# A change to a kernel

A Trainium2 kernel in Tile. Each change is traced through the code before it is run; then its result is given, and at the end why.

## The inputs

From the reference program:

~~~python
D_MODEL = 1024
BATCH = 1
SEQ = 1024
DEPTH = 1
DEC_BATCH = 1
DEC_SEQ = 32
PAST_LEN = 512
CHUNK = 64
N_META = 16
Q_BLOCK = 128
SB_HEADS = 8
SB_HEAD_DIM = 64
SB_WIDTH = SB_HEADS * SB_HEAD_DIM
HG_HEADS = 4
HG_HEAD_DIM = 128
HG_WIDTH = HG_HEADS * HG_HEAD_DIM
D_FF = 2816
EPS = 1e-6
IN_SPLITS = [SB_WIDTH, SB_WIDTH, SB_WIDTH, HG_WIDTH, HG_WIDTH, HG_WIDTH, HG_WIDTH, D_MODEL, D_MODEL]
N_IN = sum(IN_SPLITS)
kernel_name = 'streaming_stickbreak_hgrn2_macaron'
_drawn_inputs = setup_inputs
def setup_inputs(seed: int = 0) -> dict:
    key = jax.random.key(seed)
    ks = jax.random.split(key, 32)
    nrm = lambda k, s, sc: jax.random.normal(k, s, jnp.float32) * sc
    gain = lambda k, s: 1.0 + 0.02 * jax.random.normal(k, s, jnp.float32)
    L_cache = N_META + PAST_LEN
    return {
        'x_prompt': nrm(ks[0], (BATCH, SEQ, D_MODEL), 1.0),
        'x_sample': nrm(ks[1], (DEC_BATCH, DEC_SEQ, D_MODEL), 1.0),
        'cache_sb_k': nrm(ks[2], (DEPTH, DEC_BATCH, L_cache, SB_HEADS, SB_HEAD_DIM), 1.0),
        'cache_sb_v': nrm(ks[3], (DEPTH, DEC_BATCH, L_cache, SB_HEADS, SB_HEAD_DIM), 1.0),
        'state_hgrn': nrm(ks[4], (DEPTH, DEC_BATCH, HG_HEADS, HG_HEAD_DIM, HG_HEAD_DIM), 0.5),
        'meta_tokens': nrm(ks[5], (N_META, D_MODEL), 1.0),
        'ffn1_norm': gain(ks[6], (DEPTH, D_MODEL)),
        'ffn1_w_gate': nrm(ks[7], (DEPTH, D_MODEL, D_FF), D_MODEL ** -0.5),
        'ffn1_w_up': nrm(ks[8], (DEPTH, D_MODEL, D_FF), D_MODEL ** -0.5),
        'ffn1_w_down': nrm(ks[9], (DEPTH, D_FF, D_MODEL), D_FF ** -0.5),
        'mix_norm': gain(ks[10], (DEPTH, D_MODEL)),
        'w_in': nrm(ks[11], (DEPTH, D_MODEL, N_IN), D_MODEL ** -0.5),
        'b_gate': nrm(ks[12], (DEPTH, 2 * D_MODEL), 0.02),
        'hg_lb_logits': nrm(ks[13], (DEPTH + 1, HG_WIDTH), 0.1),
        'hg_out_norm': gain(ks[14], (DEPTH, HG_WIDTH)),
        'w_branch_a': nrm(ks[15], (DEPTH, SB_WIDTH, D_MODEL), SB_WIDTH ** -0.5),
        'w_branch_b': nrm(ks[16], (DEPTH, HG_WIDTH, D_MODEL), HG_WIDTH ** -0.5),
        'w_out': nrm(ks[17], (DEPTH, D_MODEL, D_MODEL), D_MODEL ** -0.5),
        'ffn2_norm': gain(ks[18], (DEPTH, D_MODEL)),
        'ffn2_w_gate': nrm(ks[19], (DEPTH, D_MODEL, D_FF), D_MODEL ** -0.5),
        'ffn2_w_up': nrm(ks[20], (DEPTH, D_MODEL, D_FF), D_MODEL ** -0.5),
        'ffn2_w_down': nrm(ks[21], (DEPTH, D_FF, D_MODEL), D_FF ** -0.5),
        'final_norm': gain(ks[22], (D_MODEL,)),
    }
def setup_inputs(seed=0):
    import zlib
    import numpy as np
    out = dict(_drawn_inputs(seed))
    spreads = {}
    factors = {'ffn1_norm': 5.47,
     'b_gate': 22.554,
     'hg_out_norm': 64.0,
     'ffn2_norm': 8.0,
     'final_norm': 7.965,
     'cache_sb_k': 8.0,
     'cache_sb_v': 6.738}
    for name, (base, spread) in spreads.items():
        noise = np.random.default_rng([zlib.crc32(name.encode()), seed]).standard_normal(out[name].shape)
        drawn = base * np.exp(spread * noise) if base else spread * noise
        out[name] = __import__('jax').numpy.asarray(drawn.astype(out[name].dtype))
    for name, factor in factors.items():
        out[name] = (out[name] * factor).astype(out[name].dtype)
    return out
~~~

## The kernel

This version passes the check below. Parts that the changes do not touch are left out, as marked.

~~~python
from contextlib import ExitStack
import numpy as np
import concourse.bass as bass
import concourse.tile as tile
from concourse import mybir
from concourse._compat import with_exitstack
F32 = mybir.dt.float32
F32R = mybir.dt.float32r
BF16 = mybir.dt.bfloat16
AF = mybir.ActivationFunctionType
ALU = mybir.AluOpType
AX = mybir.AxisListType
P = 128
D = 1024
KC = D // P
N_META = 16
SEQ = 1024
NS = 32
T = N_META + SEQ + NS
# ... lines 20 to 23 left out
QW = T // 4
# ... lines 25 to 29 left out
FC = D_FF // P
# ... lines 31 to 51 left out
        same = (s[:, None] // (2 * L)) == (s[None, :] // (2 * L))
# ... lines 53 to 55 left out
    masks.append(np.eye(BL, dtype=np.float32))
# ... lines 57 to 66 left out
def tile_encoder_step(ctx, tc, x_prompt, x_sample, cache_k, cache_v, state_hgrn, meta_tokens,
# ... lines 68 to 72 left out
    V, A, G = nc.vector, nc.scalar, nc.gpsimd
    class InOrder:
        on, last = False, None
        def queue(self, made):
            if self.on:
                if self.last is not None:
                    tc.add_manual_dep(made.ins, self.last.name, order, reason="order")
# ... lines 80 to 97 left out
    base = ctx.enter_context(tc.tile_pool(name="base", bufs=1))
    wp = ctx.enter_context(tc.tile_pool(name="wp", bufs=3))
    banks = {}
    def psum(kind):
        if "pool" in banks:
            banks.pop("pool").__exit__(None, None, None)
        if kind is not None:
            banks["pool"] = tc.tile_pool(name=kind, bufs=1, space=bass.MemoryType.PSUM)
            banks["of"] = banks["pool"].__enter__()
    dram = ctx.enter_context(tc.tile_pool(name="dram", bufs=1, space=bass.MemoryType.DRAM))
    psum("singles")
    rot = [0]
    def bank(tag=None, rotate=False):
        if rotate:
            tag = ("mm", "z", "mm", "z", "tr", "z", "o", "z")[rot[0] % 8]
            rot[0] += 1
        return banks["of"].tile([P, 512], F32, tag=tag, name=f"ps_{tag}", bufs=BANKS[tag])
    def two_banks(tag):
        return banks["of"].tile([P, 2, 512], F32, tag=tag, name=tag, bufs=2 if tag == "pu" else 1)
# ... lines 117 to 124 left out
    gains = base.tile([P, 3, KC], F32, name="gains")
# ... lines 126 to 133 left out
    class Wide:
        def __init__(self, tag, dt):
            self.tiles = [base.tile([P, KC, max(n, SLOTS[j] * QW // 2)], dt, tag=f"{tag}{j}", name=f"{tag}{j}")
                          for j, (_, n) in enumerate(TT)]
# ... lines 138 to 144 left out
    def planned(made, last):
        tc.add_manual_dep(made.ins, last.ins.name, order, reason="order")
    def weights(parts, own=None, raw=None, behind=None, later=None):
        n = 0
        if raw is None:
            raw = wp.tile([P, D], F32, tag="raw", name="raw", bufs=2)
        for src, k in parts:
            m = src.shape[-1]
            dst = raw[:, n:n + k * m]
            if k > 1:
                nc.sync.dma_start(dst.rearrange("p (k m) -> p k m", k=k),
                                  src.rearrange("(k p) m -> p k m", p=P))
            else:
                nc.sync.dma_start(dst, src)
            n += k * m
        if own is None:
            hi = wp.tile([P, D], F32R, tag="whi", name="whi")
            lo = wp.tile([P, D], F32R, tag="wlo", name="wlo")
        else:
            hi, lo = own()
        made = A.activation(hi, raw, AF.Copy)
        if behind is not None:
            planned(made, behind)
        made = V.tensor_tensor(lo, raw, hi.bitcast(F32), op=ALU.subtract)
        if later is not None:
            planned(made, later)
        return hi, lo
    mark = [None]
    def products(ps, n, terms):
        last = len(terms) - 1
        for j, (wh, wl, xh, xl) in enumerate(terms):
            PE.matmul(ps[:, :n], wh, xh, start=(j == 0), stop=False)
            PE.matmul(ps[:, :n], wh, xl, start=False, stop=False)
            mark[0] = PE.matmul(ps[:, :n], wl, xh, start=False, stop=(j == last)).ins
    def ktile(w, k):
        return w[:, k * P:(k + 1) * P]
    def split(dst_h, dst_l, src):
        A.activation(dst_h, src, AF.Copy)
        V.tensor_tensor(dst_l, src, dst_h.bitcast(F32), op=ALU.subtract)
    width = [TW]
    homes = {"junk": ("ms", 1), "diag": ("ys", 1)}
    def temp(pool, tag, bufs=2):
        tag, bufs = homes.get(tag, (tag, bufs))
        return pool.tile([P, width[0]], F32, tag=tag, name=f"t_{tag}", bufs=bufs)
    def normalise(pool, srcs, xh, xl, j, R, t0, n):
        s = slice(t0, t0 + n)
        for k in range(KC):
            g = gains[:, j, k:k + 1]
            A.activation(xh[:, k, s], srcs[k], AF.Copy, scale=g)
# ... lines 194 to 196 left out
        for first, last, eng in ((0, 5, G), (5, KC, V)):
# ... lines 198 to 203 left out
            tots.append(tot)
        def finish():
            ps = bank(rotate=True)
# ... lines 207 to 209 left out
        waiting.append(finish)
    waiting = []
# ... lines 212 to 214 left out
    def scale_rows(pool, ps, R, t0, n, eng=G):
        s = slice(t0, t0 + n)
        ms = pool.tile([P, width[0]], F32, tag="ms", name="ms", bufs=1)[:, :n]
        y = pool.tile([P, width[0]], F32, tag="ys", name="ys", bufs=1)[:, :n]
# ... lines 219 to 225 left out
    def chunks(acc, t0, n):
        return [acc[:, k, t0:t0 + n] for k in range(KC)]
    def silu(out, in_):
        if table["name"] != "silu_and_others":
            functions("silu_and_others")
        act(out, in_, AF.Silu)
    x1_dram = dram.tile([P, KC, T], F32, name="x1_dram")
    gate_dram = dram.tile([16, P, T], F32, name="gate_dram")
    x0_dram = dram.tile([P, KC, T], F32, name="x0_dram")
    x2_dram = dram.tile([P, KC, T], F32, name="x2_dram")
    mid_dram = [dram.tile([FC // 2, P, 2, 7, 2, qw], F32, name=f"mid{j}_dram") for j, qw in enumerate((QW, QW2))]
# ... lines 237 to 247 left out
    def slots(tag, j, dt, n=None, qw=QW):
        n = SLOTS[j] if n is None else n
        return base.tile([P, n, 4, qw], dt, tag=f"{tag}{j}", name=f"{tag}{j}s")
    def product(ps, w, x, first):
        wh, wl = w
        xh, xl = x
        n = xh.shape[-1]
        for k in range(4):
            for j, (a, b) in enumerate(((wh, xh), (wh, xl), (wl, xh))):
                mark[0] = PE.matmul(ps[:, :n], ktile(a, k), b[:, k, :], start=(first and k == 0 and j == 0),
                                    stop=(k == 3 and j == 2), skip_group_check=True).ins
    class Seven:
        def __init__(self, pool, t0, qw, w_gate, w_up, mids, tags, homes):
            self.pool, self.t0, self.qw, self.w_gate, self.w_up, self.tags = pool, t0, qw, w_gate, w_up, tags
            self.mids, self.homes = mids, homes
            self.B, self.X, self.ahead = {}, {}, {}
            self.gs, self.later, self.groups = [], [], 0
# ... lines 265 to 268 left out
        def where(self, g, th, b):
            c = self.t0 + (2 * b + th) * self.qw
            return g[:, c:c + self.qw]
        def send(self, i, gs):
            def part(c, th):
                return gs[c][:, self.t0:].rearrange("p (b t n) -> p b t n", b=2, t=2)[:, :, th]
            def away(name, v, left=None, right=None):
                def work():
                    if left is not None:
                        V.tensor_tensor(v, left, right, op=ALU.subtract)
                    at = self.stages.pop(0) if i == FC // 2 - 1 else ("R", "st")[len(self.later) % 2]
                    shape = [P, 2, 2, self.qw]
                    if at == "R":
                        st = base.tile(shape, F32R, tag="R", name="st")
                    elif at == "st":
# ... lines 284 to 286 left out
                    split(st[:, :, 0], st[:, :, 1], v)
                    nc.gpsimd.dma_start(self.mids[i, :, :, NAMES.index(name)], st.bitcast(F32))
                self.later.append(work)
            b11, b12, b21, b22 = (part(c, th) for c in range(2) for th in range(2))
            away("B11", b11)
            away("T1", b11, b12, b11)
            away("B21", b21)
            away("T3", b12, b22, b12)
            away("B22", b22)
            away("T2", b22, b22, b11)
            away("T4", b21, b21, b22)
        def tick(self):
            self.groups += 1
            if self.later and self.groups % 2:
                self.later.pop(0)()
        def block(self, w, c):
            return weights([(w[0][:, c * P:(c + 1) * P], KC)])
        def plain(self, cs, step=lambda q, j: None):
            qw, where = self.qw, self.where
            ws = {c: self.ahead.pop(c, None) or [self.block(w, c) for w in (self.w_gate, self.w_up)] for c in cs}
# ... lines 307 to 326 stand in the diff
        def spare(self):
            return [self.tile("raw2", [P, D], F32R) for _ in range(2)]
        def hilo(self, raw, n):
            h = wp.tile([P, D], F32R, tag="whi", name="whi")
            l = wp.tile([P, D], F32R, tag="wlo", name="wlo")
            split(h[:, :n], l[:, :n], raw)
            return [(h[:, x:x + 512], l[:, x:x + 512]) for x in range(0, n, 512)]
        def unit(self, w, i, gs, gate):
            qw, where, hilo, X = self.qw, self.where, self.hilo, self.X
            raws = []
            for x in range(2):
                raw = self.tile("raw2", [P, D]) if x else wp.tile([P, D], F32, tag="raw", name="raw", bufs=2)
                c = 2 * i + x
                nc.sync.dma_start(raw.rearrange("p (k m) -> p k m", k=KC),
                                  w[0][:, c * P:(c + 1) * P].rearrange("(k p) m -> p k m", p=P))
                raws.append(raw)
            a11, a12, a21, a22 = (r[:, x:x + 512] for r in raws for x in (0, 512))
            A11, A12 = hilo(raws[0], D)
            sa = self.tile("S", [P, D])
# ... lines 346 to 349 left out
            sb = self.tile("S", [P, D])
# ... lines 351 to 354 left out
            def out(c, th, b, part, ps):
                to = where(gs[c], th, b)
                if gate:
                    if part is not None:
                        V.tensor_tensor(to, part, ps[:, :qw], op=ALU.add)
                    silu(to, ps[:, :qw] if part is None else to)
                else:
                    if part is not None:
                        V.tensor_tensor(part, part, ps[:, :qw], op=ALU.add)
                    V.tensor_tensor(to, ps[:, :qw] if part is None else part, to, op=ALU.mult)
            parts = [self.tile("s", [P, 4, qw]) for b in range(2)]
            x, y, z = {}, {}, {}
            def first(b):
                x[b] = bank(rotate=True)
                product(x[b], A11, X["B11", b], True)
                A.activation(parts[b][:, 0], x[b][:, :qw], AF.Copy)
            def second(b):
                z[b] = bank(rotate=True)
                product(z[b], A12, X["B21", b], True)
                out(0, 0, b, parts[b][:, 0], z[b])
            def third(b):
                product(x[b], S2, X["T2", b], False)
                A.activation(parts[b][:, 1], x[b][:, :qw], AF.Copy)
            def fourth(b):
                y[b] = bank(rotate=True)
                product(y[b], S1, X["T1", b], True)
                A.activation(parts[b][:, 2], y[b][:, :qw], AF.Copy)
            def fifth(b):
                product(x[b], S3, X["T3", b], False)
                out(1, 1, b, parts[b][:, 2], x[b])
            def sixth(b):
                product(y[b], S4, X["B22", b], False)
                out(0, 1, b, parts[b][:, 1], y[b])
            def seventh(b):
                product(x[b], A22, X["T4", b], False)
                out(1, 0, b, None, x[b])
            steps = first, second, third, fourth, fifth, sixth, seventh
            if i == FC // 2 - 1 and not gate:
                for b in range(2):
                    for step in steps:
                        step(b)
            else:
                for step in steps:
                    for b in range(2):
                        step(b)
                    self.tick()
        def rest(self):
            for i in range(1, FC // 2):
                gs = [self.tile("g", [P, T]) for _ in range(2)]
                self.unit(self.w_gate, i, gs, True)
                self.unit(self.w_up, i, gs, False)
                while self.later:
                    self.later.pop(0)()
                self.send(i, gs)
        class Home:
            def __init__(self, ff, i):
                self.ff, self.i, self.at = ff, i, {}
            def load(self, b):
                ff, j = self.ff, self.i % 3
                tag, n = ((("xh0", 6), ("xh1", 6)), (("xl0", 6), ("xl1", 6)), (("xh2", 4), ("xl2", 4)))[j][b]
                t = base.tile([P, n, 2, ff.qw], F32R, tag=tag, name=f"u_{tag}")
                nc.sync.dma_start(t.bitcast(F32), ff.mids[self.i, :, b, 0:n])
                for x in range(n):
                    self.at[NAMES[x], b] = t[:, x]
            def load_rest(self):
                ff, j = self.ff, self.i % 3
                x = 6 if j < 2 else 4
                for tag, bufs in ff.homes[j]:
                    t = ff.pool.tile([P, 2, 2, ff.qw], F32R, tag=tag, name=f"u_{tag}", bufs=bufs)
                    nc.sync.dma_start(t.bitcast(F32), ff.mids[self.i, :, :, x])
# ... lines 425 to 433 left out
        def lanes(self, w, which, own=None):
            raw = wp.tile([P, D], F32, tag="raw", name="raw", bufs=2)
# ... lines 436 to 441 left out
            else:
                for l, (k, m) in enumerate(which):
# ... lines 444 to 447 left out
            ah, al = [self.tile(own[0] if own else "g", [P, 3, 2, P], F32R) for _ in range(2)]
            split(ah[:, 0], al[:, 0], a11)
            split(ah[:, 1], al[:, 1], a12)
            split(ah[:, 2], al[:, 2], a22)
            s = self.tile("S", [P, 4, 2, P])
# ... lines 453 to 456 left out
            if own and own[1]:
                sh, sl = [self.tile(own[1], [P, 4, 2, P], F32R) for _ in range(2)]
            else:
                sh = wp.tile([P, 4, 2, P], F32R, tag="whi", name="whi")
                sl = wp.tile([P, 4, 2, P], F32R, tag="wlo", name="wlo")
            split(sh, sl, s)
            out = {name: (ah[:, x], al[:, x]) for x, name in enumerate(("A11", "A12", "A22"))}
            out.update({name: (sh[:, x], sl[:, x]) for x, name in enumerate(("S3", "S2", "S1", "S4"))})
            return out
        def down(self, w, resid, final, after, early):
            qw, last = self.qw, FC // 2 - 1
            accs = [slots("acc", j, F32, None, qw) for j in range(3)]
            self.acc = acc = [accs[m // 3][:, m % 3] for m in range(KC)]
            begun = set()
            class Job:
                def __init__(job, units, mp, b=None):
                    job.units, job.mp, job.b, job.done = units, mp, b, None
                def tile(job, tag):
                    return two_banks(tag) if job.b is None else bank("o" if tag == "pf" else "z")
                def at(job, ps):
                    return ps[:, :, :qw] if job.b is None else ps[:, :qw]
                def product(job, ps, a, x, first):
                    for b in range(2) if job.b is None else (job.b,):
                        to = ps[:, b, :qw] if job.b is None else ps[:, :qw]
                        for u, (unit, W, lane) in enumerate(job.units):
                            (wh, wl), v = W[a], unit.at[x, b]
                            for j, (p, q) in enumerate(((wh, 0), (wh, 1), (wl, 0))):
                                mark[0] = PE.matmul(to, p[:, lane], v[:, q], start=(first and u == 0 and j == 0),
                                                    stop=(u == len(job.units) - 1 and j == 2),
                                                    skip_group_check=True).ins
                def out(job, mh, th, ps):
                    m = 2 * job.mp + mh
                    if job.b is None:
                        to = acc[m].rearrange("p (b t) n -> p b t n", b=2)[:, :, th]
                    else:
                        to = acc[m][:, 2 * job.b + th]
                    if (m, th, job.b) in begun or (m, th, None) in begun or (m, th, 0) in begun and job.b is None:
                        V.scalar_tensor_tensor(to, job.at(ps), 0.5, to, op0=ALU.mult, op1=ALU.add)
                    else:
                        begun.add((m, th, job.b))
                        A.activation(to, job.at(ps), AF.Copy, scale=0.5)
                def p1(job):
                    job.v = job.tile("pv")
                    job.product(job.v, "A11", "B11", True)
                    job.u = job.tile("pu")
                    A.activation(job.at(job.u), job.at(job.v), AF.Copy)
                def p2(job):
                    job.f = job.tile("pf")
                    job.product(job.f, "S3", "T3", True)
                    job.out(1, 1, job.f)
                def p3(job):
                    job.product(job.v, "A12", "B21", False)
                    job.out(0, 0, job.v)
                def p4(job):
                    job.product(job.u, "S2", "T2", False)
                    job.out(1, 0, job.u)
                def p5(job):
                    job.product(job.f, "A22", "T4", False)
                    job.out(1, 0, job.f)
                def p6(job):
                    job.product(job.u, "S1", "T1", False)
                    job.out(1, 1, job.u)
                def p7(job):
                    job.product(job.u, "S4", "B22", False)
                    job.out(0, 1, job.u)
            def run(jobs):
                queue, count = [], [0]
                def step(product):
                    product()
                    count[0] += 1
                    if queue and count[0] % 5 == 0:
                        queue.pop(0)()
                before = None
                for job in jobs:
                    step(job.p1)
                    if before:
                        step(before.p6)
                    step(job.p2)
                    step(job.p4 if job.done == "end" else job.p3)
                    if before:
                        step(before.p7)
                        if before.done:
                            queue += before.done()
                    step(job.p3 if job.done == "end" else job.p4)
                    if job.done == "end":
                        step(job.p6)
                    step(job.p5)
# ... lines 544 to 550 left out
            def add_residual(m):
                r = self.tile("s", [P, 4, qw])
                nc.sync.dma_start(r.rearrange("p q n -> p (q n)"), resid[:, m, self.t0:])
                V.tensor_tensor(acc[m], acc[m], r, op=ALU.add)
            def sends(n):
                for _ in range(n):
# ... lines 557 to 601 left out
    with tc.tile_pool(name="f1", bufs=2) as pool:
        ff = Seven(pool, 0, QW, ffn1_w_gate, ffn1_w_up, mid_dram[0],
                   dict(g=("g", 4), s=("s", 2), S=("S", 2), raw2=("raw2", 2)),
                   ((("xe2", 1),), (("xe3", 1),), (("xe0", 1), ("xe1", 1), ("st", 1))))
        B, X = ff.B, ff.X
        def f32s(tag, bufs=2):
            return pool.tile([P, 4, QW], F32, tag=tag, name=tag, bufs=bufs)
        def extra(j, dt):
            return pool.tile([P, 4, QW], dt, tag=f"xe{j}", name=f"xe{j}", bufs=1)
# ... lines 611 to 616 left out
        ODD = QW - 2 * P
# ... lines 618 to 621 left out
        rows, raws = [], {}
        def row_tiles(q):
            tag, n = (("g", 4), ("g", 4), ("raw2", 2), ("S", 2))[q]
            for h in range(2):
                xt = pool.tile([P, D], F32, tag=tag, name="xt", bufs=n)
                load(xt, 0, q * QW + h * P, P)
                rows.append(xt)
        def raw_weights(c):
            raws[c] = []
            for w in (ffn1_w_gate, ffn1_w_up):
                raw = wp.tile([P, D], F32, tag="raw", name="raw", bufs=2)
                nc.sync.dma_start(raw.rearrange("p (k m) -> p k m", k=KC),
                                  w[0][:, c * P:(c + 1) * P].rearrange("(k p) m -> p k m", p=P))
                raws[c].append(raw)
        row_tiles(0)
        for x in range(4):
            load(odds, 32 * x, x * QW + 2 * P, ODD)
# ... lines 639 to 645 left out
        R = base.tile([P, T], F32, tag="R", name="R")
        functions("silu_and_others")
        junk = pool.tile([P, 4, QW], F32, tag="xe2", name="junk", bufs=1).rearrange("p k t -> p (k t)")
        junk = junk.bitcast(BF16)[:, :D]
        latest = [None]
        def warm(n, ps):
            for _ in range(n):
                PE.matmul(ps, busy[:, :P], busy[:, P:P + 512], start=True, stop=True)
        def scales(tiles, eng, behind=None):
            m = len(tiles)
            ss = pool.tile([P, 3, 4], F32, tag="ss", name="ss", bufs=4)
            for j, xt in enumerate(tiles):
                latest[0] = A.activation(junk, xt, AF.Square, accum_out=ss[:, 0, j:j + 1])
                if behind is not None:
                    planned(latest[0], behind)
# ... lines 661 to 663 left out
            eng.tensor_tensor(r1, y, y, op=ALU.mult)
            eng.tensor_tensor(ms, ms, r1, op=ALU.mult)
            eng.tensor_scalar(ms, ms, -0.5, 1.5, op0=ALU.mult, op1=ALU.add)
            eng.tensor_tensor(r1, y, ms, op=ALU.mult)
            return [r1[:, j:j + 1] for j in range(m)]
        diags = {}
        def diagonal(q, r1, odd, eng):
            diag = diags[q] = temp(pool, "diag")
            for h in range(2):
                eng.tensor_scalar(diag[:, h * P:(h + 1) * P], ident, r1[h], None, op0=ALU.mult)
            p = slice(32 * q, 32 * q + ODD)
            return eng.tensor_scalar(diag[p, 2 * P:QW], ident[p, p], odd[p], None, op0=ALU.mult)
        def spread(q, before=0):
            diag = diags.pop(q)
            ps = bank(rotate=True)
            warm(before, ps)
            for h in range(2):
                c = slice(h * P, (h + 1) * P)
                PE.matmul(ps[:, c], ones, diag[:, c], start=True, stop=True)
            p, c = slice(32 * q, 32 * q + ODD), slice(2 * P, QW)
            PE.matmul(ps[:, c], ones[p], diag[p, c], start=True, stop=True)
            latest[0] = A.activation(R[:, q * QW:(q + 1) * QW], ps[:, :QW], AF.Copy)
        hi, lo = ([slots(tag, j, F32R) for j in range(3)] for tag in ("xh", "xl"))
        def kept(x):
            return hi[x // 3][:, x % 3], lo[x // 3][:, x % 3]
        B.update({key: kept(x) for x, key in enumerate(PLACES)})
        plain = [slots("acc", j, F32, 3) for j in range(2)]
        last = [extra(j, F32) for j in range(2)]
        def value(kh, th, b):
            return last[b] if (kh, th) == (1, 0) else plain[b][:, {(0, 0): 0, (0, 1): 1, (1, 1): 2}[kh, th]]
        def turn(q, k, ps, hs):
            ks = slice(k * P, (k + 1) * P)
            for h in hs:
                if h < 2:
                    PE.transpose(ps[:, h * P:(h + 1) * P], rows[2 * q + h][:, ks], ident)
                else:
                    p = slice(32 * q, 32 * q + ODD)
                    PE.transpose(ps[:, 2 * P:QW], odds[p, ks], ident[p, p])
        def scaled(q, k, ps, v):
            return V.scalar_tensor_tensor(v, ps[:, :QW], gains[:, 0, k:k + 1], R[:, q * QW:(q + 1) * QW],
                                          op0=ALU.mult, op1=ALU.mult)
        def columns(q, kh):
            b, th = divmod(q, 2)
            x0 = f32s("s")
            v = value(kh, th, b)
            for k in range(4):
                ps = bank(rotate=True)
                turn(q, 4 * kh + k, ps, range(3))
                A.activation(x0[:, k], ps[:, :QW], AF.Copy)
                scaled(q, 4 * kh + k, ps, v[:, k])
            nc.sync.dma_start(x0_dram[:, 4 * kh:4 * kh + 4, q * QW:(q + 1) * QW], x0)
            split(*B[kh, th, b], v)
        def first_columns():
            x0s = [f32s("s") for _ in range(2)]
            pss = [bank(rotate=True) for _ in range(KC - 1)]
            warm(18, pss[-1])
            for k in range(KC - 1):
                turn(0, k, pss[k], (0,))
            for k in range(KC - 1):
                turn(0, k, pss[k], (1, 2))
                if k < 3:
                    V.tensor_copy(x0s[0][:, k], pss[k][:, :QW])
            spread(0, 6)
            copied = latest[0]
            pss.append(bank(rotate=True))
            turn(0, KC - 1, pss[-1], range(3))
            for kh in range(2):
                v, (h, l) = value(kh, 0, 0), B[kh, 0, 0]
                for k in range(4):
# ... lines 733 to 743 stand in the diff
            v11, v12, v21, v22 = (value(*x, b) for x in ((0, 0), (0, 1), (1, 0), (1, 1)))
            t1, t2, t4, t3 = f32s("S"), f32s("S"), f32s("s"), f32s("s")
            V.tensor_tensor(t1, v12, v11, op=ALU.subtract)
            V.tensor_tensor(t2, v22, t1, op=ALU.subtract)
            V.tensor_tensor(t4, v21, t2, op=ALU.subtract)
            V.tensor_tensor(t3, v22, v12, op=ALU.subtract)
            free = slots("acc", b, F32R)
            if b == 0:
                X["T1", b] = extra(2, F32R), extra(0, F32R)
                X["T2", b] = free[:, 0], free[:, 1]
                X["T3", b] = free[:, 2], extra(3, F32R)
            else:
                X["T1", b] = free[:, 0], free[:, 1]
                X["T2", b] = free[:, 2], extra(1, F32R)
            split(*X["T1", b], t1)
            split(*X["T2", b], t2)
            if b == 1:
                free = slots("acc", 2, F32R)
                X["T3", b] = free[:, 0], free[:, 1]
            split(*X["T3", b], t3)
            X["T4", b] = B[0, 1, b]
            X["B11", b], X["B21", b], X["B22", b] = B[0, 0, b], B[1, 0, b], B[1, 1, b]
            if b == 0:
                split(*X["T4", b], t4)
            else:
                ff.t4 = t4
        PE.on = True
        r = scales([rows[0], odds, rows[1]], V)
        odd = r[1]
        wsq = [weights([], None, raws[0][0], latest[0], diagonal(0, [r[0], r[2]], odd, V))]
        first_columns()
        diagonal(1, scales(rows[2:4], G, latest[0]), odd, G)
        up1 = slots("acc", 2, F32R)
        own = lambda: [up1[:, x].rearrange("p k t -> p (k t)")[:, :D] for x in range(2)]
        ff.ahead.update({0: wsq, 1: [weights([], own if x else None, raw, latest[0])
                                     for x, raw in enumerate(raws[1])]})
        def step(q, j):
            if q < 3:
                if j == 3:
                    spread(q + 1)
                    if q < 2:
                        diagonal(q + 2, scales(rows[2 * q + 4:2 * q + 6], G, latest[0]), odd, G)
                elif j in (4, 5):
                    columns(q + 1, j - 4)
            if (q, j) in ((2, 6), (3, 1)):
                sums(q - 2)
        ff.plain((0, 1), step)
        PE.on, PE.last = False, None
        split(*X["T4", 1], ff.t4)
        constants()
        ff.rest()
        fed = {}
        homes.update(sq=("S", 2))
        def early1():
            fed["w"] = weights([(w_in[0][:, COL_ZF:COL_ZF + P], KC)])
        def after1(b):
            if "R" not in fed:
                fed.update(xh=big("xh", F32R), xl=big("xl", F32R), R=base.tile([P, T], F32, tag="R", name="R"))
            flat = [a.rearrange("p q n -> p (q n)") for a in ff.acc]
            for t0, n in TT[1:] if b else TT[:1]:
                for m in range(KC):
                    nc.sync.dma_start(x1_dram[:, m, t0:t0 + n], flat[m][:, t0:t0 + n])
                normalise(pool, [a[:, t0:t0 + n] for a in flat], fed["xh"], fed["xl"], 1, fed["R"], t0, n)
            return []
        ff.down(ffn1_w_down, x0_dram, "natural_log_exp_and_others", after1, early1)
# ... lines 809 to 813 left out
        def project(col, evac, tiles=TT):
            project_all([(col, evac)], tiles)
        def project_all(units, tiles=TT, rotate=False, between=None, ahead=()):
            ws = list(ahead) + [weights([(w_in[0][:, col:col + P], KC)]) for col, _ in units[len(ahead):]]
            pending = []
            for t0, n in tiles:
                for (wh, wl), (_, evac) in zip(ws, units):
                    ps = bank("mm", rotate=rotate)
                    products(ps, n, [(ktile(wh, k), ktile(wl, k), xh[:, k, t0:t0 + n], xl[:, k, t0:t0 + n])
                                     for k in range(KC)])
# ... lines 824 to 826 left out
                    if later:
                        pending.append(later)
# ... lines 829 to 833 left out
        def zf_unit(h):
            def evac(ps, t0, n):
                z = oab[:, h, t0:t0 + n]
                V.tensor_tensor(z, ps[:, :n], R[:, t0:t0 + n], op=ALU.mult)
                raw_gates.append(z)
# ... lines 839 to 845 left out
        PE.on = True
        project_all([zf_unit(h) for h in range(3)], TT, True, lambda: waiting and waiting.pop(0)(),
                    [fed["w"]])
        PE.on, PE.last = False, None
# ... lines 850 to 861 left out
    with tc.tile_pool(name="hg", bufs=1) as pool:
# ... lines 863 to 894 left out
        def head_units(h):
            qs, ivs, ims = heads.setdefault(h, ([], [], []))
            def evac_q(ps, t0, n):
                q = pool.tile([P, GW], F32, tag="q", name="q", bufs=4)
                V.tensor_tensor(q[:, :n], ps[:, :n], R[:, t0:t0 + n], op=ALU.mult)
                qs.append(q)
            project(COL_QH + h * P, evac_q, TD)
            def evac_i(ps, t0, n):
                ih = pool.tile([P, TW], F32, tag="ih", name="ih", bufs=2)
                V.tensor_tensor(ih[:, :n], ps[:, :n], R[:, t0:t0 + n], op=ALU.mult)
                def rows():
                    pt = bank("tr")
# ... lines 907 to 913 left out
                    A.activation(iv[:, :npr * P], pt[:, :npr * P], AF.Copy)
                    ivs.append(iv)
                    if n != GW:
                        im = pool.tile([NS, P], F32, tag="im", name="im", bufs=3)
                        A.activation(im[:w], pt[:w, 3 * P:], AF.Copy)
                        ims.append(im)
                return rows
            project(COL_IH + h * P, evac_i)
        def decays(f, kg, q, r0, wr, wf):
# ... lines 923 to 929 left out
            A.activation(mv[:, :, 0], kv[:, :, 0], AF.Copy)
            V.tensor_tensor(ov[:, :, 0], qv[:, :, 0], fv[:, :, 0], op=ALU.mult)
            A.activation(ov[:, :, 1], kv[:, :, 1], AF.Copy)
# ... lines 933 to 935 left out
            for L in (1, 2, 4, 8, 16, 32):
# ... lines 937 to 945 left out
                A.activation(nv[:, :, 1:3, :], ov[:, :, 1:3, :], AF.Copy)
# ... lines 947 to 957 left out
                ms.append(m)
# ... lines 959 to 968 left out
            A.activation(kv[:, :, 1, :], ov[:, :, 1, :], AF.Copy)
            V.tensor_tensor(qv[:, :, 1, :], mv[:, :, 1, :], pv[:, :, 0:1].to_broadcast([P, k, L]), op=ALU.mult)
            A.activation(qv[:, :, 0, :], ov[:, :, 0, :], AF.Copy)
# ... lines 972 to 976 left out
            if wr > wf:
                m, prod = tail
                a, b, i = slice(wf, wf + 16), slice(wf + 16, wr), wf // 16
                V.tensor_scalar(kd[:, r0 + wf:r0 + wf + 16], m[:, a], prod[:, i + 1:i + 2], None, op0=ALU.mult)
                A.activation(kd[:, r0 + wf + 16:r0 + wr], other[:, b], AF.Copy)
                V.tensor_scalar(qe[:, b], m[:, b], prod[:, i:i + 1], None, op0=ALU.mult)
                A.activation(qe[:, a], other[:, a], AF.Copy)
# ... lines 984 to 988 left out
        for h in range(HG):
            qs, ivs, ims = heads.pop(h)
            S = None
            for g, (t0, n) in enumerate(TT):
# ... lines 993 to 1056 left out
                    return pool.tile([P, P], F32, tag="S", name="S", bufs=4)
# ... lines 1058 to 1105 left out
    tc.add_manual_dep(V.tensor_copy(causalb, causal).ins, mark[0].name, order, reason="order")
    functions("sigmoid_and_others")
    with tc.tile_pool(name="at", bufs=1) as pool:
# ... lines 1109 to 1115 left out
        def fine(p):
            out = []
            for name in "qk":
                out.append([pool.tile([P, SEQ], F32R, tag=name + x, name=name + x) for x in "hl"])
# ... lines 1120 to 1141 left out
        def flip(at, rows, cols, tag="tr"):
# ... lines 1143 to 1154 left out
        raws, values_of, hilo, samp = {}, {}, {}, {}
# ... lines 1156 to 1231 left out
        class Cached:
# ... lines 1233 to 1237 left out
                kc = pool.tile([P, 5, P], F32, tag="raw", name="kc", bufs=3)
# ... lines 1239 to 1261 left out
            def flips(self):
                p, both = self.p, self.both
                qs, ks, vs = (samp[p][x] for x in "qkv")
# ... lines 1265 to 1279 left out
                if p % 2 == 1:
                    a1, carry = weigh([(slice(0, P), zs[:, 512:560])], 48, None)
                    a0, _ = weigh([(slice(0, P), zs[:, 0:512])], 512, carry)
# ... lines 1283 to 1313 left out
            f = pool.tile([P, T], F32, tag="raw", name="raw", bufs=3)
# ... lines 1315 to 1331 left out
        def rows_out(p, src, dp, ds, vt, vs):
            hs = slice(2 * p, 2 * p + 2)
            kt = [None]
            def block(g):
                ps = bank("mm")
                for j in range(4):
                    c = g * 512 + j * P
                    PE.transpose(ps[:, j * P:(j + 1) * P], src[:, c:c + P], ident)
                if vt is not None:
                    dst = vt[:, 4 * g:4 * g + 4, :]
                else:
                    dst = pool.tile([P, 4, P], F32, tag="kt", name="kt", bufs=1)
                A.activation(dst, ps.rearrange("p (j c) -> p j c", c=P), AF.Copy)
                r0 = g * 512
                for e in range(2):
                    nc.sync.dma_start(
                        dp[0, 0, r0:r0 + 512, 2 * p + e, :].rearrange("(j r) c -> r j c", r=P),
                        dst[:, :, e * HD:(e + 1) * HD])
# ... lines 1350 to 1398 left out
        for _ in range(9):
# ... lines 1400 to 1403 left out
        PE.on = True
# ... lines 1405 to 1430 left out
        PE.on = False
# ... lines 1432 to 1436 left out
    with tc.tile_pool(name="f2", bufs=2) as pool:
# ... lines 1438 to 1440 left out
        def merge(m):
            wh, wl = weights([(w_branch_a[0][:, m * P:(m + 1) * P], 4), (w_branch_b[0][:, m * P:(m + 1) * P], 4)])
# ... lines 1443 to 1460 left out
        ff = Seven(pool, N_META, QW2, ffn2_w_gate, ffn2_w_up, mid_dram[1],
                   dict(g=("ml", 4), s=("ga", 2), S=("gb", 2), raw2=("raw2", 2)),
                   ((("mh", 4),), (("mh", 4),), (("mh", 4), ("mh", 4), ("st", 1))))
        B, X = ff.B, ff.X
        homes.update(tot=("ga", 2), sq=("gb", 2), junk=("ms", 1))
        def squares(t0, n):
# ... lines 1467 to 1481 left out
            waiting.append(finish)
# ... lines 1483 to 1489 left out
        def operands(t0, n):
            for q in range(4):
                for c, t, w in pieces(q):
                    if not t0 <= t < t0 + n:
                        continue
                    b, th = divmod(q, 2)
# ... lines 1496 to 1502 left out
        def sums(b):
            def f32s(tag):
                return ff.tile(tag, [P, 4, QW2])
# ... lines 1506 to 1544 left out
        def out_block(cs, mids, last):
            ws = [weights([(w_out[0][c * P:(c + 1) * P, :], 1)], ff.spare if x == 2 else None) for x, c in enumerate(cs)]
# ... lines 1547 to 1575 left out
        PE.on = True
        out_block((5, 6, 7), [mids.pop(m) for m in range(5, KC)], True)
        ff.ahead[0] = [gate0[0], ff.block(ffn2_w_up, 0)]
        ff.plain((0,), lambda q, j: j == 3 and finish_one())
        PE.on, PE.last = False, None
# ... lines 1581 to 1588 left out
        def after2(half):
            if not found:
                found.append(base.tile([P, D], F32, tag="R", name="gfin"))
# ... lines 1592 to 1594 left out
            def rows(j):
# ... lines 1596 to 1599 left out
                pss = []
# ... lines 1601 to 1611 left out
                for hf in range(2):
                    cs = slice(hf * 512, (hf + 1) * 512)
# ... lines 1614 to 1628 left out
def kernel(**inputs):
# ... lines 1630 to 1633 left out
    for name in _INS + ["const"]:
        a = _constants() if name == "const" else np.ascontiguousarray(inputs[name])
        arrays[f"in_{name}_dram"] = a
        args.append(nc.dram_tensor(f"in_{name}_dram", a.shape, mybir.dt.from_np(a.dtype), kind="ExternalInput").ap())
    for i, shape in enumerate(_OUTS):
        args.append(nc.dram_tensor(f"out_{i}_dram", shape, F32, kind="ExternalOutput").ap())
# ... lines 1640 to 1643 left out
~~~

## The check

Each version is built for the chip and then run in the instruction-level simulator with its race detector on. The run must end, and the outputs must be finite and agree with the reference within bounds. A version can fail by a data race, a semaphore race, a deadlock, NaN or inf, wrong values, a read of memory that it has not written, or a refusal by the build. The simulator fills memory that was never written with NaN and refuses most reads of bytes that still belong to an earlier tile. Tile gives a tile its slot at its first write; tiles of one tag take their slots in the order in which the code first writes them, while other ready work may be reordered; a deadlock over slots is found when the kernel is built.

## Change 1, to the kernel above

~~~diff
--- before.py
+++ after.py
@@ -307,20 +307,16 @@
             gs = {c: self.tile("g", [P, T]) for c in cs}
             for q in range(4):
                 b, th = divmod(q, 2)
-                j = 0
-                for c in cs:
-                    pss = []
-                    for wh, wl in ws[c]:
-                        ps = bank(rotate=True)
-                        for kh in range(2):
-                            ks = slice(kh * 512, (kh + 1) * 512)
-                            product(ps, (wh[:, ks], wl[:, ks]), self.B[kh, th, b], kh == 0)
-                            step(q, j)
-                            j += 1
-                        pss.append(ps)
-                    to = where(gs[c], th, b)
-                    silu(to, pss[0][:, :qw])
-                    V.tensor_tensor(to, pss[1][:, :qw], to, op=ALU.mult)
+                pss = [bank(rotate=True) for c in cs for _ in range(2)]
+                for kh in range(2):
+                    ks = slice(kh * 512, (kh + 1) * 512)
+                    for j, (wh, wl) in enumerate(x for c in cs for x in ws[c]):
+                        product(pss[j], (wh[:, ks], wl[:, ks]), self.B[kh, th, b], kh == 0)
+                        step(q, kh * len(pss) + j)
+                        if kh and j % 2:
+                            to = where(gs[cs[j // 2]], th, b)
+                            silu(to, pss[j - 1][:, :qw])
+                            V.tensor_tensor(to, pss[j][:, :qw], to, op=ALU.mult)
             self.gs += [gs[c] for c in cs]
             if len(self.gs) == 2:
                 self.send(0, self.gs)
@@ -733,11 +729,11 @@
                     ps = pss[4 * kh + k]
                     made = scaled(0, 4 * kh + k, ps, v[:, k])
                     if 4 * kh + k > 2:
-                        planned(V.tensor_copy(x0s[kh][:, k], ps[:, :QW]), made)
-                    if (kh, k) == (0, 3):
-                        wsq.append(weights([], None, raws[0][1], copied, made))
+                        planned(A.activation(x0s[kh][:, k], ps[:, :QW], AF.Copy), made)
                     if k % 2:
                         split(h[:, k - 1:k + 1], l[:, k - 1:k + 1], v[:, k - 1:k + 1])
+                if kh == 0:
+                    wsq.append(weights([], None, raws[0][1], copied, made))
                 nc.sync.dma_start(x0_dram[:, 4 * kh:4 * kh + 4, :QW], x0s[kh])
             warm(5, bank(rotate=True))
         def sums(b):
~~~

### Trace

1. The diff, hunk by hunk.
 - Hunk 1, `Seven.plain`: for each q, all `2*len(cs)` PSUM tiles are made up front. The kh loop becomes the outer one, and `step` gets the index `kh * len(pss) + j`. Silu and multiply run after each odd j of the second kh pass. It touches the rotating bank tags `mm`, `z`, `tr`, `o`, the `g` tiles and the weights in `ws`.
 - Hunk 2a, `first_columns`: the x0 copies for columns above 2 move from VectorE to ScalarE (PSUM to SBUF tag `s`).
 - Hunk 2b: `wsq.append(weights(...))` moves from inside k=3 to after the k loop of kh=0. It touches `raws[0][1]` and the tags `whi` and `wlo`.

2. Hunk 1, indices. For `cs=(0, 1)`, the generator `(x for c in cs for x in ws[c])` yields gate0, up0, gate1, up1, so j=0..3. At j=1, `cs[j // 2]` is 0, and silu reads `pss[0]`, the multiply `pss[1]`. At j=3 it is c=1 with `pss[2]` and `pss[3]`. Step indices run 0..7 as before. For `cs=(0,)` they run 0..3, so `j == 3 and finish_one()` still fires. The pairing is right.

3. Hunk 1, accumulation. `product(..., kh == 0)` sets start only on the first matmul into each tile. Four groups are now open at once. The Trainium skill's PSUM page warns that when two groups open at once in the same bank × quadrant both use start, the second start clears the first group's written bits. Here every tile is `[P, 512]` F32, 2 KiB per partition, so each has its own bank. This suspicion closes on the shape in `bank`.

4. Size of each bank tag. `BANKS` is left out, but `first_columns` fixes it. It makes seven tiles with `pss = [bank(rotate=True) for _ in range(KC - 1)]` and writes all seven with `turn`. It then calls `spread(0, 6)`, which makes an eighth. Each of the seven is still needed by `scaled`, which reads `R`, and this part of `R` is written from the eighth tile. So eight consecutive rotation entries are live together. Any eight consecutive entries of `("mm", "z", "mm", "z", "tr", "z", "o", "z")` hold mm twice, z four times, tr once and o once. The passing kernel therefore needs at least 2+4+1+1 = 8 banks, and PSUM has eight 2 KiB banks. Hence mm=2, z=4, tr=1, o=1 exactly.

5. What `step` asks for. For q<3, j=3 calls `spread(q + 1)` (one rotating bank). Index 4 calls `columns(q + 1, 0)` (four banks), and index 5 calls `columns(q + 1, 1)` (four more). With r the rotation value at the start of q:
 - `pss[0..3]` take r..r+3;
 - spread takes r+4;
 - the first columns call takes r+5..r+8;
 - the second takes r+9..r+12.
 One q with q<3 advances the rotation by 13.

6. Question: do the columns tiles need banks that `pss` still holds? Index 4 falls after the kh=1 product into `pss[0]`. Entry r+8 has the tag of `pss[0]`. Its last reader is `silu(to, pss[j - 1][:, :qw])` at j=1, later in the code but on ScalarE, with its inputs complete. That read may move forward, so r+8 alone does not block.

7. Index 5 falls after the kh=1 product into `pss[1]`. At that point `pss[2]` and `pss[3]` have only their kh=0 half. Entry r+10 has the tag of `pss[2]`, and r+11 that of `pss[3]`. For mm or z another slot of the same tag can be free, such as the one a columns tile has just released. For tr or o there is only one slot.

8. By hand at q=0. The printed rotating calls before it are seven, plus spread, plus the eighth `pss`, plus `warm(5, bank(rotate=True))`, which is 10; 10 mod 8 = 2.
 - `pss` = mm, z, tr, z (entries 2 to 5), with `pss[2]` = tr.
 - spread = o.
 - `columns(1, 0)` = z, mm, z, mm.
 - `columns(1, 1)` = z, then tr.
 That tr tile is first written by `turn(1, 5, ps, range(3))`, a `PE.transpose`. The only tr slot belongs to `pss[2]`, which is released after its last accessors: the kh=1 product at j=2 and then silu at j=3.

9. Could that kh=1 product run ahead of the blocked transpose? `PE.on = True` is set before `first_columns` and cleared only after `ff.plain((0, 1), step)`. While it is on, `queue` does `tc.add_manual_dep(made.ins, self.last.name, order, reason="order")`, tying each TensorE instruction to the preceding one. The hook that calls `queue` is in left-out lines, but the switch around this region is printed. The j=2 product follows the transposes of `columns(1, 1)` in code order, so it waits for the blocked transpose. The transpose waits for the tr slot, the slot for `pss[2]`'s release, and the release for that product. The cycle is closed.

10. Does this rest on r=2, given that left-out lines 639 to 645 might rotate further? A cycle arises when entry r+2 or r+3 is 4 (tr) or 6 (o), that is r mod 8 in {1, 2, 3, 4}. The three q values use r0, r0+5 and r0+2.
 - r0=0 gives 0, 5, 2: q=2 fails.
 - r0=5 gives 5, 2, 7: q=1 fails.
 - r0=6 gives 6, 3, 0: q=1 fails.
 - r0=7 gives 7, 4, 1: q=1 fails.
 - r0 of 1 to 4 fails at q=0.
 Every start meets a cycle, so the exact rotation does not matter.

11. Contrast with the removed lines. There index 5 came after the second half of the third tile, and the fourth tile was not yet made. So when `columns(q + 1, 1)` ran, no half-accumulated tile was held. The count agrees with the passing code.

12. Hunk 2a. `A.activation(x0s[kh][:, k], ps[:, :QW], AF.Copy)` reads PSUM and writes fp32 SBUF, both legal on ScalarE. `planned(..., made)` only schedules it after the VectorE `scaled` read; Tile serializes the two engines' reads of the same bank. It closes there.

13. Hunk 2b. `made` after the kh=0 loop is still `scaled(0, 3, ...)`, the same anchor, and `copied` is set before the loop. `raws[0][1]` was loaded by `raw_weights`, whose call is in left-out lines. The append still precedes `ff.plain`, which reads `ahead[0]`. Nothing fails here.

14. Weighing. Hunk 2 is sound and the index arithmetic of hunk 1 is right. The fault is holding four PSUM tiles open across the `columns` calls. With one tr and one o bank and TensorE held in code order, a transpose waits for a bank whose owner needs a later matmul. This holds on every schedule and for every rotation start, and a slot cycle is found when the kernel is built. The forecast is a deadlock.

Verdict before the run: it deadlocks (chance of passing: 4 in 100).

### Result

The version deadlocked.

~~~text
DeadlockException: Deadlock detected!
Tile t_ys_522 (needed by I-525, InstTensorScalarPtr from kernel.py::671) is waiting for a slot of tag 'ys' of pool 'f1' (bufs=1); all of that tag's slots are held by t_ys_344.
Tile S_785 (needed by I-789, InstTensorTensor from kernel.py::742) is waiting for a slot of tag 'S' (without tag= or offset=, a tile's tag is its name) of pool 'f1' (bufs=2); all of that tag's slots are held by xt_119, xt_121.
Tile ps_tr_407 (needed by I-408, InstMatmult from kernel.py::85) is waiting for a slot of tag 'tr' of pool 'singles' (bufs=1); all of that tag's slots are held by ps_tr_280.
Tile raw2_953 (needed by I-954, InstDMACopy from kernel.py::336) is waiting for a slot of tag 'raw2' (without tag= or offset=, a tile's tag is its name) of pool 'f1' (bufs=2); all of that tag's slots are held by xt_111, xt_113.
Tile raw_1429 (needed by I-1430, InstDMACopy from kernel.py::336) is waiting for a slot of tag 'raw' (without tag= or offset=, a tile's tag is its name) of pool 'wp' (bufs=2); all of that tag's slots are held by raw_1191, raw_951.
Tile whi_955 (needed by I-957, InstActivation from kernel.py::182) is waiting for a slot of tag 'whi' (without tag= or offset=, a tile's tag is its name) of pool 'wp' (bufs=3); all of that tag's slots are held by whi_153, whi_232, whi_270.
If the tiles on a line above must be live at the same time, raise bufs= for their tag or give some of them another tag.
  line 1636, in kernel: with tile.TileContext(nc) as tc:
~~~

## Trying a fix

Step 9 found it: ps_tr_407, needed by matmul I-408, waits for the one `tr` slot, held by ps_tr_280. The repair must complete all four products before `columns(q + 1, 1)`; `sums(0)` must stay behind that call, since xt_119 and xt_121 hold `S`.

~~~diff
--- before.py
+++ after.py
@@ -780,7 +780,7 @@
                     if q < 2:
                         diagonal(q + 2, scales(rows[2 * q + 4:2 * q + 6], G, latest[0]), odd, G)
-                elif j in (4, 5):
-                    columns(q + 1, j - 4)
-            if (q, j) in ((2, 6), (3, 1)):
+                elif j in (4, 7):
+                    columns(q + 1, j // 7)
+            if (q, j) in ((2, 7), (3, 1)):
                 sums(q - 2)
         ff.plain((0, 1), step)
~~~

At index 7 every second-half product precedes the transposes, so silu and multiply can free all four banks without a later matmul. Index 4 takes rotation entries r+5 to r+8, which need no slot that a half-filled `tr`, `o` or `mm` pair holds. The risk is that the last silu and multiply follow the step in code and must run ahead; they are ready by then. A hidden second slot fault weighs less. Chance of passing: 83 in 100.

The patched version passed the check.

The run confirms that the cycle is gone with the new call indices (not run on a chip). The patch cures the fault and keeps the half-major order; it gives up the earlier place of `columns(q + 1, 1)` and `sums(0)` on the queue. "must complete all four products" is too strong: taking the callback's tiles from a tag with slots to spare, such as `z` with its four by step 4, could also avoid the held slot. That `sums(0)` "must stay behind that call" is not shown; nor did any run test hunk 2 alone.

## Why change 1 failed

The deciding rule is that a tile gets its slot at its first write, so a tag with one slot cannot pass to a tile whose first write the holder's last product has to follow. The check's slot rule and the printed `add_manual_dep` line give it. Before the change, index 5 came after the second half of the third tile, and the fourth was not yet made, so no holder needed a later matmul.

On a chip. The build stops while the instructions are being ordered, so no program exists and nothing reaches a chip.

The trace in hindsight. The forecast was right, and steps 8 and 9 decided it: step 8 finds the two claims on `tr`, and step 9 ties the later product behind the blocked transpose. Step 4 inferred the bank counts without `BANKS`; the message confirms one `tr` slot, while one `o` slot was not shown. Step 9 rested on a left-out TensorE hook, and the result agrees with it. Step 10 removed the need to know the rotation start; the tile numbers fit a start of 2, and the other starts were not run. The patched version's pass agrees with the point of step 6, that a silu or multiply written after the callback can run ahead once its products are complete.

To carry over. When a change keeps several accumulating PSUM tiles open while a callback writes new ones on an ordered TensorE queue, list the tag of each open tile and each callback tile. A cycle closes when every slot of a callback tile's tag is held by tiles that still need a later matmul; for a tag with one slot, one such holder is enough.
